# A change to a kernel

A Trainium2 kernel in Tile. Each change is traced through the code before it is run; then its result is given, and at the end why.

## The inputs

From the reference program:

~~~python
D_MODEL = 2048
BATCH = 1
SEQ = 256
DEPTH = 1
ATTN_HEADS = 16
ATTN_HEAD_DIM = D_MODEL // ATTN_HEADS
ATTN_WIDTH = ATTN_HEADS * ATTN_HEAD_DIM
DILATED_PATTERNS = ((128, 1), (512, 4), (2048, 16))
ATTN_BLOCK = 128
SSM_EXPAND = 2
SSM_INNER = SSM_EXPAND * D_MODEL
SSM_HEAD_DIM = 64
SSM_HEADS = SSM_INNER // SSM_HEAD_DIM
SSM_GROUPS = 8
SSM_STATE = 128
SSM_CONV = 4
SSM_CHUNK = 128
SSM_CONV_DIM = SSM_INNER + 2 * SSM_GROUPS * SSM_STATE
RMS_EPS = 1e-6
IN_SIZES = (ATTN_WIDTH, ATTN_WIDTH, ATTN_WIDTH, ATTN_WIDTH,
            SSM_INNER, SSM_CONV_DIM, SSM_HEADS, D_MODEL, D_MODEL)
N_IN = 4 * ATTN_WIDTH + SSM_INNER + SSM_CONV_DIM + SSM_HEADS + 2 * D_MODEL
kernel_name = 'hybrid_dilated_attn_ssd_block'
_drawn_inputs = setup_inputs
def setup_inputs(seed: int = 0) -> dict:
    key = jax.random.key(seed)
    ks = jax.random.split(key, 16)
    f32 = jnp.float32
    def dense(k, fan_in, fan_out):
        return jax.random.normal(k, (DEPTH, fan_in, fan_out), f32) * fan_in ** -0.5
    def gain(k, n):
        return 1.0 + 0.02 * jax.random.normal(k, (DEPTH, n), f32)
    x = jax.random.normal(ks[0], (BATCH, SEQ, D_MODEL), f32)
    norm_w = gain(ks[1], D_MODEL)
    w_in = dense(ks[2], D_MODEL, N_IN)
    conv_w = jax.random.normal(ks[3], (DEPTH, SSM_CONV, SSM_CONV_DIM), f32) * SSM_CONV ** -0.5
    conv_b = 0.01 * jax.random.normal(ks[4], (DEPTH, SSM_CONV_DIM), f32)
    u = jax.random.uniform(ks[5], (DEPTH, SSM_HEADS), f32)
    dt0 = jnp.exp(u * (math.log(0.1) - math.log(0.001)) + math.log(0.001))
    dt_bias = dt0 + jnp.log(-jnp.expm1(-dt0))
    a_log = jnp.log(jax.random.uniform(ks[6], (DEPTH, SSM_HEADS), f32, 1.0, 16.0))
    d_skip = gain(ks[7], SSM_HEADS)
    ssm_norm_w = gain(ks[8], SSM_INNER)
    w_attn_branch = dense(ks[9], ATTN_WIDTH, D_MODEL)
    w_ssm_branch = dense(ks[10], SSM_INNER, D_MODEL)
    w_out = dense(ks[11], D_MODEL, D_MODEL)
    final_norm_w = 1.0 + 0.02 * jax.random.normal(ks[12], (D_MODEL,), f32)
    return {'x': x, 'norm_w': norm_w, 'w_in': w_in, 'conv_w': conv_w, 'conv_b': conv_b,
            'dt_bias': dt_bias, 'a_log': a_log, 'd_skip': d_skip, 'ssm_norm_w': ssm_norm_w,
            'w_attn_branch': w_attn_branch, 'w_ssm_branch': w_ssm_branch, 'w_out': w_out,
            'final_norm_w': final_norm_w}
def setup_inputs(seed=0):
    import zlib
    import numpy as np
    out = dict(_drawn_inputs(seed))
    spreads = {}
    factors = {'norm_w': 3.446,
     'conv_b': 27.121,
     'd_skip': 64.0,
     'ssm_norm_w': 28.607,
     'final_norm_w': 8.424}
    for name, (base, spread) in spreads.items():
        noise = np.random.default_rng([zlib.crc32(name.encode()), seed]).standard_normal(out[name].shape)
        drawn = base * np.exp(spread * noise) if base else spread * noise
        out[name] = jnp.asarray(drawn.astype(out[name].dtype))
    for name, factor in factors.items():
        out[name] = (out[name] * factor).astype(out[name].dtype)
    return out
~~~

## The kernel

This version passes the check below. Parts that the changes do not touch are left out, as marked.

~~~python
from contextlib import ExitStack, nullcontext
import numpy as np
import concourse.bass as bass
import concourse.tile as tile
from concourse import mybir
from concourse._compat import with_exitstack
F32 = mybir.dt.float32
F32R = mybir.dt.float32r
AF = mybir.ActivationFunctionType
ALU = mybir.AluOpType
PSUM = bass.MemoryType.PSUM
P = 128
S = 256
D = 2048
NH = 16
INNER = 4096
GROUPS = 8
SH = 64
EPS = 1e-6
KT = D // P
UNIT = 1024
UK = 8
UB = 2
SCALE = float(P) ** -0.5
L_AHEAD = 120
M_AHEAD = 200
T_LAGS = 1, 1
W_BUFS, H_BUFS = 5, 4
N_WARM = 4
X_CUTS = ((0, 1), (1, 2), (2, 4), (4, 6), (6, 8), (8, 10))
N_FINE = 4
N_ACT_X = 1
DT_LAG, CB_LAG, TURN_LAG, GT_LAG, Y_LAG, S_LAG, M_LAG = 2, 5, 3, 2, 11, 2, 2
Y_AFTER = 0, 0
GS_BEFORE = {0: (0, 1), 4: (2,)}
A_ORDERS = {0: (0, 1, 2, 4, 3, 6, 5, 7), 2: (0, 2, 1, 4, 3, 6, 5, 7)}
V_ORDERS = {0: (0, 1, 2, 4, 3, 5, 6, 7), 2: (0, 2, 1, 4, 3, 5, 6, 7)}
G_ORDERS = {c: (0, 2, 1, 4, 3, 5, 6, 7) for c in (0, 2)}
O_LEFT = {0: {0: (0, 3), 4: (1, 5)}, 2: {}}
O_ORDERS = {0: (0, 1, 2, 4, 3, 6, 5, 7), 2: None}
RX_UNITS = {c: 16 + c for c in range(1, 8)}
NEG = -1.0e30
S_QUADS = {
    ("ssm", 0): (5, 7, 8, 10, 11, 13), ("ssm", 2): (3, 5, 7, 8, 10, 11, 13),
    ("v", 0): (2, 4, 5, 6), ("v", 2): (2, 4, 5, 6), ("ga", 0): (2, 4, 5, 6), ("ga", 2): (2, 4, 5, 6),
    ("attn", 0): (2, 4, 6), ("attn", 2): (2, 4, 6), ("out", 0): (3, 5), ("out", 2): (3, 5),
}
SX_Y = S_QUADS[("ssm", 2)]
Y_SPARE = {q: int(q in S_QUADS[("ssm", 0)] and q in S_QUADS[("ssm", 2)]) for q in SX_Y}
SX_X = (2, 4, 5, 6)
O_BEHIND = 7, 14, 15, 17
SUMS_ATT = [(t, q) for t in [(n, c) for n in ("ga", "attn", "out") for c in (0, 2)] for q in S_QUADS[t]]
ATT_QUADS = sorted({*S_QUADS[("attn", 0)], *S_QUADS[("attn", 2)]})
SUMS_SSM = [(t, q) for t in (("ssm", 0), ("ssm", 2), ("v", 0), ("v", 2)) for q in S_QUADS[t]]
SUM_UNITS = 2, 9, 16
LEFT_EVERY, ATT_EVERY = 11, 4
SUM_LAG = 3
OFF_Q, OFF_K, OFF_V, OFF_ZA = 0, D, 2 * D, 3 * D
OFF_ZS = 4 * D
OFF_X = OFF_ZS + INNER
OFF_B = OFF_X + INNER
OFF_C = OFF_B + GROUPS * P
OFF_DT = OFF_C + GROUPS * P
OFF_GA = OFF_DT + SH
OFF_GS = OFF_GA + D
def weight_plan():
    plan = []
    def cols(tag, src, off, n_kt):
        plan.append((tag, "a", src, off, n_kt, P))
    def rows(tag, src, off, n_kt):
        plan.append((tag, "b", src, off, n_kt, 512))
    def pair(tag, src, off, n_kt):
        plan.append((tag, "p", src, off, n_kt, 1024))
    plan.append((("first", 0), "m", "w_in", (OFF_B, OFF_C, OFF_X, OFF_ZS), KT, 512))
    plan.append((("dt", 0), "a", "w_in", OFF_DT, KT, SH))
    for g in range(GROUPS):
        for c in GS_BEFORE.get(g, ()):
            rows(("gs", c), "w_in", OFF_GS + c * 512, KT)
        if g > 0:
# ... lines 80 to 85 left out
    for c in (0, 2):
        pair(("ssm", c), "w_ssm_branch", c * 512, 2 * KT)
    for c in (0, 2):
        pair(("v", c), "w_in", OFF_V + c * 512, KT)
# ... lines 90 to 93 left out
    for c in (0, 2):
        pair(("ga", c), "w_in", OFF_GA + c * 512, KT)
    for c in (0, 2):
        pair(("attn", c), "w_attn_branch", c * 512, KT)
    for c in (0, 2):
        pair(("out", c), "w_out", c * 512, KT)
    return plan
PLAN = weight_plan()
FIRST = {}
N_UNITS = 0
# ... lines 104 to 106 left out
def lay_weights(mats):
    out = np.empty((N_UNITS, P, UNIT), np.float32)
    for tag, form, src, off, n_kt, w in PLAN:
        if form == "m":
            m = np.concatenate([mats[src][:, o : o + P] for o in off], axis=1)
        else:
            m = mats[src][:, off : off + w]
        uk = UNIT // w
        n = n_kt // uk
        if form == "p":
            m = m.reshape(n // 2, 2, P, 2, 512)
            for q in range(n // 2):
                f = FIRST[tag] + 2 * q
                if q in S_QUADS[tag]:
                    out[f] = np.concatenate([m[q, 0, :, 0], m[q, 1, :, 0]], axis=1)
                    out[f + 1] = np.concatenate([m[q, 0, :, 1], m[q, 1, :, 1]], axis=1)
                else:
                    out[f : f + 2] = m[q].reshape(2, P, UNIT)
            continue
        out[FIRST[tag] : FIRST[tag] + n] = m.reshape(n, uk, P, w).transpose(0, 2, 1, 3).reshape(n, P, UNIT)
    return out
N_PK = 16 + 4 * 48 + 48 + 32 + 32 + 2
def lay_params(norm_w, conv_w, conv_b, ssm_norm_w, d_skip, dt_bias, a_log):
    pk = np.zeros((P, N_PK), np.float32)
    pk[:, 0:16] = norm_w.reshape(16, P).T
    pk[:, 16:208] = conv_w.reshape(4, 48, P).transpose(2, 0, 1).reshape(P, 192)
    pk[:, 208:256] = conv_b.reshape(48, P).T
    pk[:, 256:288] = ssm_norm_w.reshape(32, P).T
    pk[:64, 288:320] = d_skip.reshape(32, 2)[:, 0][None, :]
    pk[64:, 288:320] = d_skip.reshape(32, 2)[:, 1][None, :]
    pk[:SH, 320] = dt_bias
    pk[:SH, 321] = a_log
    return pk
N_CST = 384 * 3 + 128 * 3
# ... lines 141 to 146 left out
    m2 = (dist >= 0) & (dist % 4 == 0)
# ... lines 148 to 160 left out
def hybrid_block(ctx: ExitStack, tc: tile.TileContext, wall, xt, x, pk_d, cst_d, fw_d, out):
# ... lines 162 to 164 left out
    lead = ctx.enter_context(tc.tile_pool(name="lead", bufs=1))
    big = ctx.enter_context(tc.tile_pool(name="big", bufs=1))
    stream = ctx.enter_context(tc.tile_pool(name="stream", bufs=4))
    cpool = ctx.enter_context(tc.tile_pool(name="const", bufs=1))
    dram = ctx.enter_context(tc.tile_pool(name="dram", bufs=1, space=bass.MemoryType.DRAM))
    ps = ctx.enter_context(tc.tile_pool(name="ps", bufs=1, space=PSUM))
    pk = lead.tile([P, N_PK], F32, name="pk", tag="pk")
    half = lead.tile([P, 2], F32, name="half", tag="half")
    a_neg = lead.tile([SH, 1], F32, name="a_neg", tag="a_neg")
    cw = lead.tile([P, 240], F32, name="cw", tag="cw")
    XT = big.tile([P, KT, 2 * S], F32R, name="XT", tag="xm")
    cst = cpool.tile([P, N_CST - 768], F32, name="cst", tag="cst")
# ... lines 177 to 182 left out
    def bank(tag, bufs, name):
        return ps.tile([P, 512], F32, name=name, tag=tag, bufs=bufs)
# ... lines 185 to 188 left out
    def behind_unit(n, f):
        on_unit.setdefault(n, []).append(f)
    def ring(name):
        return stream.tile([P, UNIT], F32, name=name, tag="w", bufs=W_BUFS)
    def spill(kept, key, name, src, shape):
        kept[key] = dram.tile([P, *shape], F32, name=name, tag=name)
        nc.sync.dma_start(kept[key], src)
    def sum_jobs(jobs, units, places):
        def get(tag, q, t, b11, behind):
            n = FIRST[tag] + 2 * q
            for dst, src in ((t, wall[n + 1]), (b11, wall[n, :, :512])):
                gp.tensor_copy(dst[:, 0:1], behind)
                nc.sync.dma_start(dst, src)
        def add(tag, q, t, b11, res, behind):
            gp.tensor_copy(res[:, 0:1], behind)
            ve.tensor_tensor(res[:, :512], t[:, :512], b11, ALU.subtract)
            ve.tensor_tensor(res[:, 512:], t[:, 512:], res[:, :512], ALU.subtract)
            spill(presum, (tag, q), f"t_{tag[0]}{tag[1]}_{q}", res, [UNIT])
# ... lines 207 to 210 left out
    def load(n, cuts=(0, UNIT)):
        if n not in loaded:
            loaded[n] = stream.tile([P, UNIT], F32, name=f"w{n}", tag="w", bufs=W_BUFS)
        for a, b in zip(cuts, cuts[1:]):
            nc.sync.dma_start(loaded[n][:, a:b], wall[n, :, a:b])
    def unit(n, shape):
# ... lines 217 to 219 left out
        h = stream.tile([P, UNIT], F32R, name=f"h{n}", tag="h", bufs=H_BUFS)
        l = stream.tile([P, UNIT], F32R, name=f"l{n}", tag="l", bufs=H_BUFS)
# ... lines 222 to 230 left out
    def split(src, hi, lo, scale=1.0):
        ac.activation(hi, src, AF.Copy, scale=scale)
        if isinstance(scale, float):
            ve.tensor_tensor(lo, src, hi.bitcast(F32), ALU.subtract)
        else:
            ve.scalar_tensor_tensor(lo, src, scale, hi.bitcast(F32), ALU.mult, ALU.subtract)
    def blocks(t, c):
        return [t[:, i, (c + j) * 512 : (c + j + 1) * 512] for i in range(2) for j in range(2)]
    def kt_of(t, kt):
        return t[kt // 8][:, kt % 8, :] if isinstance(t, list) else t[:, kt, :]
    def two_kts(t, q):
        t, q = (t[q // 4], q % 4) if isinstance(t, list) else (t, q)
        return t[:, 2 * q : 2 * q + 2, :]
    now = [0]
    due = []
    def after(ticks, f, inside=0):
        due.append((now[0] + ticks + inside / 2, f))
    def run_due(until):
        while True:
            ready = [d for d in due if d[0] <= until]
            if not ready:
                break
            d = min(ready, key=lambda e: e[0])
            due.remove(d)
            d[1]()
    def tick(final=False):
        now[0] += 1
        run_due(float("inf") if final else now[0])
    def gemm_a(tag, xs_of, acc=None):
        tick()
        name = f"{tag[0]}{tag[1]}"
# ... lines 262 to 272 left out
    def gemm_dt(src):
# ... lines 274 to 280 left out
        for u, tag in enumerate("hl"):
            hl = stream.tile([P, UNIT], F32R, name=f"{tag}{n}", tag=tag, bufs=H_BUFS)
# ... lines 283 to 293 left out
        return acc
    def project(tag, acc=None):
        return gemm_a(tag, lambda kt: XT[:, kt, :], acc)
    def gemm_first(tag, prepare, load_on):
        name = f"{tag[0]}{tag[1]}"
        accs = [bank("g", 4, f"ps_{name}_{j}") for j in range(4)]
        for u in range(KT // UB):
# ... lines 301 to 306 left out
            for kk in range(UB):
                kt = u * UB + kk
                m = kt_of(yT, kt)
                for j, acc in enumerate(accs):
                    js = slice(j * P, (j + 1) * P)
                    pe.matmul(acc, h[:, kk, js], m, start=(kt == 0), stop=False)
                    pe.matmul(acc[:, S:], l[:, kk, js], m[:, :S], start=False, stop=(kt == KT - 1))
        return accs
    def evac(acc, out_ap, name, scale=1.0):
        lo = ev.tile([P, S], F32, name=f"lo_{name}", tag="lo", bufs=2)
        ac.activation(lo, acc[:, S:], AF.Copy, scale=scale)
        if scale == 1.0:
            ve.tensor_tensor(out_ap, acc[:, :S], lo, ALU.add)
        else:
            ve.scalar_tensor_tensor(out_ap, acc[:, :S], scale, lo, ALU.mult, ALU.add)
    def th_tile(name):
        if ev is ssm_pool[0]:
            return ev.tile([P, S], F32, name=f"th_{name}", tag="th", bufs=2)
        return lead.tile([P, S], F32, name=f"th_{name}", tag="pk")
    def half_silu(h, out_ap, name):
        th = th_tile(name)
        ac.activation(th, h, AF.Tanh)
        ve.scalar_tensor_tensor(out_ap, th, 1.0, h, ALU.add, ALU.mult)
    def gemm_b(tag, x_of, acc="g"):
        name = f"{tag[0]}{tag[1]}"
        accs = [bank(acc, 4 if acc == "g" else 2, f"ps_{name}_{i}") for i in range(2)]
        for u in range(KT // UB):
            if u % 2 == 0:
                tick()
            h, l = unit(FIRST[tag] + u, (UB, 512))
            for kk in range(UB):
                kt = u * UB + kk
                x = x_of(kt)
                for i in range(2):
                    xh = x[:, i * P : (i + 1) * P]
                    xl = x[:, S + i * P : S + (i + 1) * P]
                    pe.matmul(accs[i], xh, h[:, kk], start=(kt == 0), stop=False)
                    pe.matmul(accs[i], xh, l[:, kk], start=False, stop=False)
                    pe.matmul(accs[i], xl, h[:, kk], start=False, stop=(kt == KT - 1))
        return accs
    def keep_left(key, x, spare, t):
        sx = t.bitcast(F32R).rearrange("p (e n s) -> p e n s", e=2, n=4)[:, :, spare:]
        turn_x(sx, t.rearrange("p (n m) -> p n m", n=2), x, spare)
        spill(lefts, key, f"sxd_{key[0]}{key[1]}", sx.bitcast(F32), [2, 4 - spare, P])
    def plain_unit(tag, q):
        return FIRST[tag] + 2 * max(n for n in range(q + 1) if n not in S_QUADS[tag])
    def new_sx(pool, bufs, spare, name):
        return pool.tile([P, 2, 4 - spare, P], F32R, name=f"sx_{name}", tag=f"sx{spare}", bufs=bufs)
    def fetch_left(kept, pool, bufs, key, x, spare, u):
        def get(behind):
            sx = new_sx(pool, bufs, spare, f"{key[0]}{key[1]}")
            gp.tensor_copy(sx[:, 0, 0, 0:1], behind)
            nc.sync.dma_start(sx.bitcast(F32), lefts[key])
            kept[key[1]] = left_parts(sx, x, spare)
        behind_unit(u, get)
    def left_parts(sx, x, spare):
        parts = [(sx[:, 0, n], sx[:, 1, n]) for n in range(4 - spare)]
        return [(x[:, 0, P:S], x[:, 0, S + P :])] + parts if spare else parts
    def turn_x(sx, temp, x, spare=0):
        a = temp[:, 0].rearrange("p (k i s) -> p k i s", k=2, i=2)
# ... lines 367 to 369 left out
        a11, a21, a12, a22 = a[:, 0, 0], a[:, 0, 1], a[:, 1, 0], a[:, 1, 1]
        ve.tensor_tensor(s[:, 0], a21, a22, ALU.add)
        ve.tensor_tensor(s[:, 1], a21, a11, ALU.subtract)
        ve.tensor_tensor(s[:, 2], s[:, 0], a11, ALU.subtract)
        ve.tensor_tensor(s[:, 3], a12, s[:, 2], ALU.subtract)
        if spare:
            split(s[:, 0], x[:, 0, P:S], x[:, 0, S + P :])
        split(s[:, spare:], sx[:, 0], sx[:, 1])
        return left_parts(sx, x, spare)
    def gemm_pair(tag, x_of, n_kt, sxs, swap, extra={}, close=1, order=None):
        name = f"{tag[0]}{tag[1]}"
        quads = S_QUADS[tag]
        n_q = n_kt // 2
        first = FIRST[tag]
        tags = ("g", "g", "g", "g"), ("m1", "m1", "m2", "m2")
        e_tags, p_tags = tags[::-1] if swap else tags
        def banks(ts, s):
            return [bank(t, 4 if t == "g" else 2, f"{s}_{name}_{n}") for n, t in enumerate(ts)]
        def triple(acc, xh, xl, h, l, start, stop):
            pe.matmul(acc, xh, h, start=start, stop=False)
            pe.matmul(acc, xh, l, start=False, stop=False)
            pe.matmul(acc, xl, h, start=False, stop=stop)
        es = banks(e_tags, "ps")
        prods = []
        order = order or range(n_q)
        seven = [q for q in order if q in quads]
        for at, q in enumerate(order):
            tick()
            for f in extra.get(q, ()):
                f()
            ks = [x_of(2 * q + k) for k in range(2)]
            a = [[(x[:, i * P : (i + 1) * P], x[:, S + i * P : S + (i + 1) * P]) for x in ks] for i in range(2)]
            n = first + 2 * q
            if q not in quads:
                ready = [] if at <= n_q - close else ready
                ready += [(a, k, *unit(n + k, (2, 512))) for k in range(2)]
                if n_q - close <= at < n_q - 1:
                    continue
                steps = [(e, i, c) for e in ready for i in range(2) for c in range(2)]
                if at == n_q - 1:
                    steps.sort(key=lambda s: s[1:])
                for e, i, c in steps:
                    ae, k, h, l = e
                    triple(
                        es[2 * i + c], *ae[i][k], h[:, c], l[:, c],
                        start=(at == 0 and k == 0), stop=(at == n_q - 1 and e is ready[-1]),
                    )
                continue
            if not prods:
                prods = banks(p_tags, "pp")
            made = (tag, q) in presum
            wa, wb = ring(f"wa{n}"), ring(f"wb{n}")
            nc.sync.dma_start(wa, wall[n])
            if made:
                wt = ring(f"wt{n}")
                nc.sync.dma_start(wt, presum[tag, q])
                nc.sync.dma_start(wb[:, 512:], wall[n + 1, :, 512:])
            else:
                wt = wb
                nc.sync.dma_start(wb, wall[n + 1])
            def hl(where, suffix, tags, bufs):
                return [
                    where.tile([P, UNIT], F32R, name=f"{t}{suffix}{n}", tag=t, bufs=bufs) for t in tags
                ]
            def part(src, h, l):
                ac.activation(h, src, AF.Copy)
                ve.tensor_tensor(l, src, h.bitcast(F32), ALU.subtract)
            two = lambda t: t.rearrange("p (k m) -> p k m", k=2)
            with tc.high_priority(L_AHEAD):
                if not made:
                    ve.tensor_tensor(wt[:, :512], wt[:, :512], wa[:, :512], ALU.subtract)
                ha, la = hl(stream, "a", "hl", H_BUFS)
                part(wa, ha, la)
                hc, lc = hl(stream, "c", "hl", H_BUFS)
                part(wb[:, 512:], hc[:, :512], lc[:, :512])
                if not made:
                    ve.tensor_tensor(wt[:, 512:], wt[:, 512:], wt[:, :512], ALU.subtract)
                t2 = wt[:, 512:].unsqueeze(1).to_broadcast([P, 2, 512])
                ve.tensor_tensor(two(wa), two(wa), t2, ALU.subtract)
                ht, lt = hl(mul, "t", ("ht", "lt"), 2)
                part(wt, ht, lt)
                hu, lu = hl(mul, "u", ("ht", "lt"), 2)
                part(wa, hu, lu)
            sx = sxs[q]
            lo, hi = slice(0, 512), slice(512, 1024)
            go, end = q == seven[0], q == seven[-1]
            for acc, x, h, l, cs, own in (
                (prods[0], a[0][0], ha, la, lo, True),
                (es[0], a[0][1], ha, la, hi, False),
                (es[1], sx[3], hc, lc, lo, False),
                (prods[1], sx[0], ht, lt, lo, True),
                (prods[2], sx[2], ht, lt, hi, True),
                (prods[3], sx[1], hu, lu, lo, True),
                (es[2], a[1][1], hu, lu, hi, False),
            ):
                triple(acc, *x, h[:, cs], l[:, cs], start=(own and go), stop=(own and end))
        return es, prods
    def fold(prods, dst):
        d11, d12, d21, d22 = dst
        p1, p5, p6, p7 = prods
        ac.activation(d11, p1, AF.Copy)
        ac.activation(d22, p5, AF.Copy)
        ve.tensor_tensor(d12, p6, d11, ALU.add)
        ve.tensor_tensor(d21, p7, d12, ALU.add)
        ve.tensor_tensor(d12, d12, d22, ALU.add)
        ve.tensor_tensor(d22, d21, d22, ALU.add)
    def gates(tag, th, src, scales=(0.5, 0.5)):
        accs = gemm_b(tag, lambda kt: kt_of(src, kt))
        for i in range(2):
            ac.activation(th[:, i, tag[1] * 512 : tag[1] * 512 + 512], accs[i], AF.Tanh, scale=scales[i])
    def rsqrt_rows(sums, n, name):
        var = lead.tile([P, 2], F32, name=f"var_{name}", tag="var", bufs=1)
        ve.tensor_scalar(var, sums, 1.0 / n, EPS, ALU.mult, ALU.add)
        r = lead.tile([P, 2], F32, name=f"r_{name}", tag="rr", bufs=1)
        gp.tensor_tensor(r, var, half, ALU.pow)
        hr = lead.tile([P, 2], F32, name=f"hr_{name}", tag="hr", bufs=1)
        ve.tensor_scalar(hr, r, 0.5, None, ALU.mult)
        return r, hr
    def spread(r, name):
        diag = ev.tile([P, S], F32, name=f"diag_{name}", tag="eh", bufs=2)
        rb = bank("m2", 2, f"rb_{name}")
        for i in range(2):
            ve.tensor_scalar(diag[:, i * P : (i + 1) * P], ident, r[:, i : i + 1], None, ALU.mult)
            pe.matmul(rb[:, i * P : (i + 1) * P], ones, diag[:, i * P : (i + 1) * P], start=True, stop=True)
        return rb
    xr = big.tile([P, KT, S], F32, name="xr", tag="yo1a")
    early = big.tile([P, 13, S], F32, name="early", tag="yo1b")
    dts, rx = early[:SH, :12, :], early[:, 12, :]
    def half_kts(name, tag):
        return big.tile([P, KT // 2, 2 * S], F32R, name=name, tag=tag)
    yT = [half_kts(f"yT{n}", f"yo0{n}") for n in "ab"]
    ssq = cpool.tile([P, 2, S], F32, name="ssq", tag="ssq")
    ve.memset(ssq, 0.0)
# ... lines 503 to 505 left out
    th_s = big.tile([P, 2, D], F32, name="th_s", tag="sgs")
    nc.sync.dma_start(pk[:, :KT], pk_d[:, :KT])
    for n, (a, b) in enumerate(X_CUTS):
        (nc.scalar if n < N_ACT_X else nc.sync).dma_start(xr[:, a:b, :], xt[:, a:b, :])
        if n < 2:
            load(0, (n * UNIT // 2, (n + 1) * UNIT // 2))
        elif n < 5:
            load(n - 1)
    ac.activation(a_neg, half[:SH, 0:1], AF.Exp)
    def split_x(kt):
        split(xr[:, kt], kt_of(yT, kt)[:, :S], kt_of(yT, kt)[:, S:], scale=pk[:, kt : kt + 1])
    def fetch(dst, src, behind):
        gp.tensor_copy(dst[:, 0:1], behind)
        nc.sync.dma_start(dst, src)
    def load_behind(n, behind):
        loaded[n] = ring(f"w{n}")
        fetch(loaded[n], wall[n], behind)
    behind_unit(0, lambda behind: load_behind(4, behind))
    def load_on(u):
        if u:
            load(u + 4)
        if u < 3:
            nc.sync.dma_start(xr[:, 2 * u + 10 : 2 * u + 12, :], xt[:, 2 * u + 10 : 2 * u + 12, :])
        if u == 3:
            nc.sync.dma_start(pk[:, KT:], pk_d[:, KT:])
    def x_block(n):
        return th_s[:, n // 2, n % 2 * D // 2 : (n % 2 + 1) * D // 2]
    def fetch_x(n, behind):
        fetch(x_block(n), x[n // 2 * P : (n // 2 + 1) * P, n % 2 * D // 2 : (n % 2 + 1) * D // 2], behind)
# ... lines 535 to 539 left out
    def later_rx(n):
        def copy(behind):
            rx_of[n] = rxs[:, n]
            gp.tensor_copy(rx_of[n][:, 0:1], behind)
            gp.tensor_copy(rx_of[n], rx)
        return copy
    def norm_x(c):
        cs = slice(2 * c, 2 * c + 2)
        r = rx_of.get(c, rx)
        ve.tensor_tensor(xr[:, cs], xr[:, cs], r.unsqueeze(1).to_broadcast([P, 2, S]), ALU.mult)
        for kt in range(2 * c, 2 * c + 2):
            split(xr[:, kt], XT[:, kt, :S], XT[:, kt, S:], scale=pk[:, kt : kt + 1])
    acum_d = dram.tile([SH, S], F32, name="acum_d", tag="acum_d")
    with tc.tile_pool(name="ssm", bufs=2) as sp:
        ev = sp
        ssm_pool.append(sp)
        for tag in ("lo", "eh", "th"):
            sp.tile([P, S], F32, name=f"first_{tag}", tag=tag, bufs=2)
        rxs = sp.tile([P, 12, S], F32, name="rxs", tag="gt", bufs=1)
        dtT = sp.tile([P, 2, SH], F32, name="dtT", tag="dtT", bufs=1)
        acT = sp.tile([P, 2, SH], F32, name="acT", tag="acT", bufs=1)
        crT = sp.tile([P, SH], F32, name="crT", tag="crT", bufs=1)
        part = sp.tile([P, 4], F32, name="part", tag="part", bufs=1)
        sums = sp.tile([P, 2], F32, name="sums", tag="sums", bufs=1)
        sp.tile([P, 16], F32, name="line_s", tag="line", bufs=1)
        def dt_sum(acc):
            hx, lx = dts[:, 6, :], dts[:, 7, :]
            ac.activation(hx, acc[:SH, S:], AF.Copy)
            ac.activation(lx, acc[SH:, :S], AF.Copy)
            ve.tensor_tensor(hx, acc[:SH, :S], hx, ALU.add)
            ve.tensor_tensor(hx, hx, lx, ALU.add)
        def dt_chain():
            used = []
            def tmp():
                used.append(0)
                return dts[:, len(used) - 1, :]
# ... lines 576 to 600 left out
        def dt_turn(dt, ac_t):
            tp = bank("m1", 2, "dt_tp")
            for i, src in enumerate((dt, ac_t)):
                for c in range(2):
                    o = (2 * i + c) * SH
                    pe.transpose(tp[:, o : o + SH], src[:, c * P : (c + 1) * P], ident[:SH, :SH])
            ve.tensor_copy(dtT, tp[:, 0:128].rearrange("p (c h) -> p c h", c=2))
            ve.tensor_copy(acT, tp[:, 128:256].rearrange("p (c h) -> p c h", c=2))
            lastb = bank("m2", 2, "lastb")
            pe.matmul(lastb[:, :SH], sel, acT[:, 0], start=True, stop=True)
            ve.tensor_tensor(crT, lastb[:, :SH], acT[:, 0], ALU.subtract)
        def collect(acc, name):
            raw = sp.tile([P, 260], F32, name=f"raw_{name}", tag="raw", bufs=3)
            gp.memset(raw[:, 0:4], 0.0)
            evac(acc, raw[:, 4:], name)
            return raw
        def conv(raw, ct, out_ap, name, late=False):
            if late:
                ve.tensor_tensor(raw[:, 4:], raw[:, 4:], rx_of[7], ALU.mult)
            h = ev.tile([P, S], F32, name=f"cv_{name}", tag="eh", bufs=2)
            ac.activation(h, raw[:, 4:], AF.Identity, scale=cw[:, 144 + ct : 145 + ct], bias=cw[:, 192 + ct : 193 + ct])
            for k in range(3):
                ve.scalar_tensor_tensor(
                    h, raw[:, 1 + k : 1 + k + S], cw[:, 48 * k + ct : 48 * k + ct + 1], h, ALU.mult, ALU.add
                )
            half_silu(h, out_ap, name)
        def make_cb(g, bt, ct_, cb):
            p = bank("m1", 2, f"cbp{g}")
            pe.matmul(p[:, :S], bt[:, :P], ct_, start=True, stop=True)
            pe.matmul(p[:, S : S + P], bt[:, P:], ct_[:, P:], start=True, stop=True)
            ve.tensor_tensor(cb, p[:, :384], mask3, ALU.mult)
        def decays(g, i, cb, state):
            if i == 0:
                state["gt"] = sp.tile([P, 8, 384], F32, name=f"gt{g}", tag="gt", bufs=1)
            t = 4 * g + i
            acb = sp.tile([P, 2, S], F32, name=f"acb{t}", tag="acb", bufs=1)
# ... lines 637 to 651 left out
        def turn(g, state):
            state["xdt"] = sp.tile([P, 2, 2, 4, 64], F32, name=f"xdt{g}", tag="xdt", bufs=1)
# ... lines 654 to 684 left out
        def gather(u, yp, xs, zs):
            if True:
                y1 = sp.tile([P, 2, S], F32, name=f"y1_{u}", tag="y1", bufs=1)
# ... lines 688 to 700 left out
        def new_group(g):
            return (
                sp.tile([P, S], F32, name=f"bt{g}", tag="bt", bufs=1),
                sp.tile([P, S], F32, name=f"ct{g}", tag="ct", bufs=1),
                sp.tile([P, 384], F32, name=f"cb{g}", tag="cb", bufs=2),
            )
        def new_pair(u, name):
            return sp.tile([P, 2, S], F32, name=f"{name}{u}", tag=name, bufs=4)
# ... lines 709 to 716 left out
        def find_r():
            for n in range(4):
                ac.activation(x_block(n), x_block(n), AF.Square, accum_out=part[:, n : n + 1])
            ve.tensor_tensor(sums, part[:, 0:4:2], part[:, 1:4:2], ALU.add)
            r, hr = rsqrt_rows(sums, D, "x")
            hr_x.extend(hr[:, i : i + 1] for i in range(2))
            ve.tensor_copy(rx, spread(r, "x")[:, :S])
            ve.tensor_scalar(cw, pk[:, 16:256], 0.5, None, ALU.mult)
        def finish_z0():
            ve.tensor_tensor(zh0, zh0, rx_of[7], ALU.mult)
            half_silu(zh0, zh0, "z0")
# ... lines 728 to 740 left out
        for c in GS_BEFORE[0]:
            gates(("gs", c), th_s, yT, hr_x)
        sums_at = big.tile([P, 4, UNIT], F32, name="sums_at", tag="yo1b")
        at = sums_at[:, 3]
# ... lines 745 to 749 left out
        def left_x(q, behind):
            gp.tensor_copy(at[:, 0:1], behind)
            keep_left(("x", q), two_kts(XT, q), 0, at)
        for n, q in enumerate(SX_X):
            behind_unit(begin + 3 + n * LEFT_EVERY, lambda behind, q=q: left_x(q, behind))
        for g in range(GROUPS):
            if g:
                for c in GS_BEFORE.get(g, ()):
                    gates(("gs", c), th_s, XT)
                group = new_group(g)
                conv(collect(project(("B", g)), f"B{g}"), 32 + g, group[0], f"B{g}")
                conv(collect(project(("C", g)), f"C{g}"), 40 + g, group[1], f"C{g}")
                after(CB_LAG, lambda a=(g, *group): make_cb(*a), 1)
            cb = group[2]
            state = {"xs": [first["xs"]], "zs": [first["zs"]]} if g == 0 else {"xs": [], "zs": []}
            for t in range(max(4 * g, 1), 4 * g + 4):
                u, i = divmod(t, 2)
# ... lines 767 to 769 left out
                if t % 4 == 3:
                    gate = 4 * len(GS_BEFORE.get(g + 1, ()))
                    after(TURN_LAG + gate * 3 // 4, lambda a=(g, state): turn(*a))
                    y_lag = Y_LAG + gate
                    for k in range(4):
                        after(GT_LAG + k if k < 3 else y_lag - 2, lambda a=(g, k, cb, state): decays(*a))
                    after(y_lag, lambda a=(g, state): scan(*a), 1)
                    for q in (2 * g, 2 * g + 1):
                        if q in SX_Y:
                            after(
                                y_lag + 2 + Y_AFTER[1] + q % 2 * 3,
                                lambda q=q, g=g: keep_left(
                                    ("y", q), two_kts(yT, q), Y_SPARE[q], at if g < 6 else ring(f"sxt_y{q}")
                                ),
                            )
# ... lines 785 to 788 left out
                zh = ev.tile([P, S], F32, name=f"zh{t}", tag="eh", bufs=2)
                evac(acc, zh, f"z{t}", scale=0.5)
                half_silu(zh, state["zs"][-1][:, i], f"z{t}")
        gates(("gs", 3), th_s, XT)
        tick(final=True)
    mul = ctx.enter_context(tc.tile_pool(name="mul", bufs=1))
    def scale_gate():
        tot = bank("m1", 2, "tot_y")
        for i in range(2):
            for n in range(2):
                pe.matmul(
                    tot[:, 2 * i : 2 * i + 2], ssq[:, n, i * P : (i + 1) * P], ones[:, 0:2],
                    start=(n == 0), stop=(n == 1),
                )
        _, hr = rsqrt_rows(tot[:, 0:4:2], INNER, "y")
        for i in range(2):
            ac.activation(th_s[:, i], th_s[:, i], AF.Identity, scale=hr[:, i : i + 1], bias=hr[:, i : i + 1])
    xk = ctx.enter_context(tc.tile_pool(name="xk", bufs=1))
    sx_of_x = {}
    for n, q in enumerate(SX_X[:1]):
        fetch_left(sx_of_x, xk, 1, ("x", q), two_kts(XT, q), 0, FIRST[("ssm", 2)] + 24 + 4 * n)
    with tc.tile_pool(name="xp", bufs=1) as xp:
        sxs = {}
        for q in SX_Y:
            fetch_left(sxs, xp, sum(s == Y_SPARE[q] for s in Y_SPARE.values()), ("y", q), two_kts(yT, q), Y_SPARE[q], plain_unit(("ssm", 0), q - 3 if q in S_QUADS[("ssm", 0)] else 12))
        for c in (0, 2):
            es, prods = gemm_pair(
                ("ssm", c), lambda kt: kt_of(yT, kt), 2 * KT, sxs, c == 2, {} if c else {2: [scale_gate]}
            )
            tmp = [mul.tile([P, UNIT], F32, name=f"tmp_{t}{c}", tag=t, bufs=2) for t in ("ht", "lt")]
            dst = [t[:, n * 512 : n * 512 + 512] for t in tmp for n in range(2)]
            fold(prods, dst)
            for d, e, g in zip(dst, es, blocks(th_s, c)):
                ve.tensor_tensor(d, e, d, ALU.add)
                ve.tensor_tensor(g, g, d, ALU.mult)
    def open_gate(c, es, prods):
        dst = blocks(th_a, c)
        fold(prods, dst)
        for d, e in zip(dst, es):
            ve.tensor_tensor(d, e, d, ALU.add)
            ac.activation(d, d, AF.Tanh, scale=0.5)
    vt = big.tile([P, 2, D], F32, name="vt", tag="yo1a")
    th_a = big.tile([P, 2, D], F32, name="th_a", tag="yo1b")
    xl = ctx.enter_context(tc.tile_pool(name="xl", bufs=1))
    dc = xl.tile([P, 768], F32, name="dc", tag="dc")
    dist_c, count_c = dc[:, :384], dc[:, 384:]
    behind_unit(FIRST[("v", 2)] + 1, lambda behind: fetch(dc, cst_d[:, :768], behind))
    if True:
        for n, q in enumerate(SX_X[1:]):
            fetch_left(sx_of_x, xl, len(SX_X) - 1, ("x", q), two_kts(XT, q), 0, FIRST[("v", 0)] + 1 + n)
        for c in (0, 2):
            es, prods = gemm_pair(("v", c), lambda kt: XT[:, kt, :], KT, sx_of_x, c == 2, order=V_ORDERS[c])
            dst = blocks(vt, c)
            fold(prods, dst)
            for d, e in zip(dst, es):
                ve.tensor_tensor(d, e, d, ALU.add)
    sx_of_o = {}
    with tc.tile_pool(name="att", bufs=2) as ap:
        ev = ap
        oaT = [half_kts("oaTa", "yo0a")]
        def scores(h, q, k, p):
            sps = bank("m1", 2, f"sps{h}")
            pe.matmul(sps[:, :P], q[:, :P], k[:, :P], start=True, stop=True)
            pe.matmul(sps[:, P:384], q[:, P:], k, start=True, stop=True)
            t = cpool.tile([P, 384], F32, name=f"t{h}", tag="ssq")
            slope = 2.0 ** (-8.0 * (h + 1) / NH)
            ve.scalar_tensor_tensor(t, dist_c, slope / SCALE, sps[:, :384], ALU.mult, ALU.add)
            st = ap.tile([P, 8], F32, name=f"st{h}", tag="st", bufs=1)
            parts = ((0, P), (P, 384))
            for i, (a, b) in enumerate(parts):
                ve.tensor_reduce(st[:, i : i + 1], t[:, a:b], mybir.AxisListType.X, ALU.max)
            ve.tensor_scalar(st[:, 2:4], st[:, 0:2], -SCALE, None, ALU.mult)
            for i, (a, b) in enumerate(parts):
                ac.activation(p[:, a:b], t[:, a:b], AF.Exp, scale=SCALE, bias=st[:, 2 + i : 3 + i])
# ... lines 863 to 868 left out
            for i, (a, b) in enumerate(parts):
                ve.tensor_scalar(p[:, a:b], p[:, a:b], st[:, 6 + i : 7 + i], None, ALU.mult)
        def turn_p(h, p, pT):
            tps = bank("m1", 2, f"ptp{h}")
            for i in range(3):
                pe.transpose(tps[:, i * P : (i + 1) * P], p[:, i * P : (i + 1) * P], ident)
            ac.activation(pT, tps[:, :384], AF.Copy)
        def mix(h, pT, za):
            ops = bank("m2", 2, f"ops{h}")
            o = za
            hs = slice(h * P, (h + 1) * P)
            pe.matmul(ops[:, :S], vt[:, 0, hs], pT[:, :S], start=True, stop=False)
            pe.matmul(ops[:, P:S], vt[:, 1, hs], pT[:, S:384], start=False, stop=True)
            ve.tensor_tensor(o, ops[:, :S], za, ALU.mult)
            if h == 8:
                oaT.append(half_kts("oaTb", "yo0b"))
            split(o, kt_of(oaT, h)[:, :S], kt_of(oaT, h)[:, S:])
            q = h // 2
            if h % 2 == 1 and q in ATT_QUADS:
                keep_left(("o", q), two_kts(oaT, q), 0, mul.tile([P, UNIT], F32, name=f"sxt_o{q}", tag="ht", bufs=2))
# ... lines 889 to 895 left out
        for h in range(NH):
            q, k = (ap.tile([P, S], F32, name=f"{n}T{h}", tag=f"{n}T", bufs=2) for n in "qk")
            for n, d in (("q", q), ("k", k)):
                evac(project((n, h)), d, f"{n}{h}")
            p = ap.tile([P, 384], F32, name=f"p{h}", tag="p", bufs=2)
            pT = ap.tile([P, 384], F32, name=f"pT{h}", tag="pT", bufs=1)
            za = ap.tile([P, S], F32, name=f"za{h}", tag="za", bufs=3)
            after(S_LAG + (6, 4, 2)[max(h - 13, 0)], lambda a=(h, pT, za): mix(*a))
            after(S_LAG + (3 if h < 15 else 1), lambda a=(h, p, pT): turn_p(*a))
            after(S_LAG + (h == 0), lambda a=(h, q, k, p): scores(*a))
            zh = ev.tile([P, S], F32, name=f"zah{h}", tag="eh", bufs=2)
            evac(project(("za", h)), zh, f"za{h}", scale=0.5)
            half_silu(zh, za, f"za{h}")
        for n, q in enumerate(ATT_QUADS):
            fetch_left(
                sx_of_o, xl if n else xk, max(1, n and len(SX_X) - 1), ("o", q), two_kts(oaT, q), 0, FIRST[("ga", 2)] + O_BEHIND[n]
            )
        for c in (0, 2):
            es, prods = gemm_pair(("ga", c), lambda kt: XT[:, kt, :], KT, sx_of_x, c == 2, order=G_ORDERS[c])
            open_gate(c, es, prods)
        tick(final=True)
    with tc.tile_pool(name="fin", bufs=2) as fp:
        fin = vt
        def turn_m(c, pair, b):
            tp = bank(b, 4 if b == "g" else 2, f"mtp{c}{pair}")
            for kk in range(2):
                for i in range(2):
                    o = c * 512 + (2 * pair + kk) * P
                    pe.transpose(tp[:, kk * S + i * P : kk * S + (i + 1) * P], th_s[:, i, o : o + P], ident)
            ks = slice(4 * c + 2 * pair, 4 * c + 2 * pair + 2)
            split(tp.rearrange("p (k s) -> p k s", k=2), mT[:, ks, :S], mT[:, ks, S:])
        def merge(c, i, acc):
            cs = slice(c * 512, (c + 1) * 512)
            ta, ts = th_a[:, i, cs], th_s[:, i, cs]
            ve.scalar_tensor_tensor(ta, ta, 1.0, acc, ALU.add, ALU.mult)
            ve.scalar_tensor_tensor(ts, ta, 0.5, ts, ALU.mult, ALU.add)
        def attend(c):
            es, prods = gemm_pair(("attn", c), lambda kt: kt_of(oaT, kt), KT, sx_of_o, c == 2, order=A_ORDERS[c])
            dst = blocks(vt, c)
            with tc.high_priority(M_AHEAD) if c else nullcontext():
                fold(prods, dst)
                for n in (0, 2, 1, 3):
                    ve.tensor_tensor(dst[n], es[n], dst[n], ALU.add)
                    merge(c + n % 2, n // 2, dst[n])
        attend(0)
        mT = big.tile([P, KT, 2 * S], F32R, name="mT", tag="xm")
        for n in range(4):
            after(T_LAGS[n // 2], lambda a=(n // 2, n % 2, "g"): turn_m(*a))
        attend(2)
        for n in range(4):
            after(M_LAG + 1 + n // 2, lambda a=(2 + n // 2, n % 2, ("m1", "m2")[n % 2]): turn_m(*a))
        for n in range(4):
            i, cs = n // 2, slice(n % 2 * UNIT, (n % 2 + 1) * UNIT)
            behind_unit(
                FIRST[("out", 0)] + (1, 3, 5, 8)[n],
                lambda behind, i=i, cs=cs: fetch(fin[:, i, cs], x[i * P : (i + 1) * P, cs], behind),
            )
        fw = big.tile([P, D], F32, name="fw", tag="yo0b")
        behind_unit(FIRST[("out", 0)] + 12, lambda behind: fetch(fw, fw_d.partition_broadcast(P), behind))
        fs = fp.tile([P, 2, 64], F32, name="fs", tag="fs", bufs=1)
        spare = big.tile([P, 8, 512], F32, name="spare", tag="yo0a")
        sxs = {}
        def left_m(n, q):
            both = int(q in S_QUADS[("out", 0)])
            sxs[q] = turn_x(new_sx(fp, 1 + both, both, f"m{q}"), spare[:, 4 + 2 * n : 6 + 2 * n], two_kts(mT, q), both)
        for c0 in (0, 2):
            es, prods = gemm_pair(
                ("out", c0), lambda kt: mT[:, kt, :], KT, sxs, c0 == 2,
                {q: [lambda a=a: left_m(*a)] for q, a in O_LEFT[c0].items()},
                2 if c0 else 1, O_ORDERS[c0],
            )
            fold(prods, [spare[:, n] for n in range(4)])
            for i in range(2):
                fc = fin[:, i, c0 * 512 : c0 * 512 + 1024]
                ve.tensor_tensor(fc, fc, spare[:, 2 * i : 2 * i + 2].rearrange("p n m -> p (n m)"), ALU.add)
            for i in range(2):
                f = fs[:, i, :8]
                for c, acc in zip((c0, c0 + 1), es[2 * i : 2 * i + 2]):
                    cs = slice(c * 512, (c + 1) * 512)
                    y = fp.tile([P, 512], F32, name=f"y{c}{i}", tag="y", bufs=2)
                    ve.tensor_tensor(y, fin[:, i, cs], acc, ALU.add)
                    ac.activation(acc, y, AF.Square, scale=float(D) ** -0.5, accum_out=f[:, c : c + 1])
                    ve.tensor_tensor(fin[:, i, cs], y, fw[:, cs], ALU.mult)
                    if c == 2:
                        gp.tensor_tensor(f[:, 4:5], f[:, 0:1], f[:, 1:2], ALU.add)
                        gp.tensor_tensor(f[:, 4:5], f[:, 4:5], f[:, 2:3], ALU.add)
                        gp.tensor_scalar(f[:, 5:6], f[:, 4:5], EPS, None, ALU.add)
                    if c == 3:
                        gp.tensor_tensor(f[:, 6:7], f[:, 3:4], f[:, 5:6], ALU.add)
                        gp.tensor_tensor(f[:, 7:8], f[:, 6:7], half[:, 0:1], ALU.pow)
        for i in range(2):
            r = fs[:, i, 7:8]
            for c in range(4):
                cs = slice(c * 512, (c + 1) * 512)
                if c == 0 or (c == 3 and i == 0):
                    ac.activation(fin[:, i, cs], fin[:, i, cs], AF.Copy, scale=r)
                else:
                    ve.tensor_scalar(fin[:, i, cs], fin[:, i, cs], r, None, ALU.mult)
                queue = nc.scalar if c % 2 == 0 else nc.sync
                queue.dma_start(out[i * P : (i + 1) * P, cs], fin[:, i, cs])
def kernel(x, norm_w, w_in, conv_w, conv_b, dt_bias, a_log, d_skip, ssm_norm_w,
           w_attn_branch, w_ssm_branch, w_out, final_norm_w):
# ... lines 998 to 1007 left out
    arrays = {
        "wall": lay_weights(mats),
        "xt": np.ascontiguousarray(x2.T.reshape(KT, P, S).transpose(1, 0, 2)),
        "x": x2,
# ... lines 1012 to 1016 left out
    args = [
        nc.dram_tensor(f"in_{n}", a.shape, mybir.dt.from_np(a.dtype), kind="ExternalInput").ap()
        for n, a in arrays.items()
    ]
    out = nc.dram_tensor("out_0", (S, D), F32, kind="ExternalOutput").ap()
# ... lines 1022 to 1026 left out
~~~

## The check

Each version is built for the chip and then run in the instruction-level simulator with its race detector on. The run must end, and the outputs must be finite and agree with the reference within bounds. A version can fail by a data race, a semaphore race, a deadlock, NaN or inf, wrong values, a read of memory that it has not written, or a refusal by the build. The simulator fills memory that was never written with NaN and refuses most reads of bytes that still belong to an earlier tile. Tile gives a tile its slot at its first write; tiles of one tag take their slots in the order in which the code first writes them, while other ready work may be reordered; a deadlock over slots is found when the kernel is built.

## Change 1, to the kernel above

~~~diff
--- before.py
+++ after.py
@@ -55,6 +55,8 @@
 SUM_UNITS = 2, 9, 16
 LEFT_EVERY, ATT_EVERY = 11, 4
 SUM_LAG = 3
+ROOM_SSM = 4
+GA_TICKS = 6
 OFF_Q, OFF_K, OFF_V, OFF_ZA = 0, D, 2 * D, 3 * D
 OFF_ZS = 4 * D
 OFF_X = OFF_ZS + INNER
@@ -376,7 +378,8 @@
             split(s[:, 0], x[:, 0, P:S], x[:, 0, S + P :])
         split(s[:, spare:], sx[:, 0], sx[:, 1])
         return left_parts(sx, x, spare)
-    def gemm_pair(tag, x_of, n_kt, sxs, swap, extra={}, close=1, order=None):
+    seats = {}
+    def gemm_pair(tag, x_of, n_kt, sxs, swap, extra={}, close=1, order=None, room={}):
         name = f"{tag[0]}{tag[1]}"
         quads = S_QUADS[tag]
         n_q = n_kt // 2
@@ -418,15 +421,22 @@
             if not prods:
                 prods = banks(p_tags, "pp")
             made = (tag, q) in presum
-            wa, wb = ring(f"wa{n}"), ring(f"wb{n}")
+            def place(kind):
+                if not room.get(kind):
+                    t = ring(f"{kind}{n}")
+                    return t[:, 512:] if kind == "wc" else t
+                seats[kind] = seats.get(kind, -1) + 1
+                return room[kind][seats[kind] % len(room[kind])]
+            wa = ring(f"wa{n}")
             nc.sync.dma_start(wa, wall[n])
             if made:
-                wt = ring(f"wt{n}")
+                wt, wc = place("wt"), place("wc")
                 nc.sync.dma_start(wt, presum[tag, q])
-                nc.sync.dma_start(wb[:, 512:], wall[n + 1, :, 512:])
+                nc.sync.dma_start(wc, wall[n + 1, :, 512:])
             else:
-                wt = wb
-                nc.sync.dma_start(wb, wall[n + 1])
+                wt = ring(f"wb{n}")
+                wc = wt[:, 512:]
+                nc.sync.dma_start(wt, wall[n + 1])
             def hl(where, suffix, tags, bufs):
                 return [
                     where.tile([P, UNIT], F32R, name=f"{t}{suffix}{n}", tag=t, bufs=bufs) for t in tags
@@ -441,7 +451,7 @@
                 ha, la = hl(stream, "a", "hl", H_BUFS)
                 part(wa, ha, la)
                 hc, lc = hl(stream, "c", "hl", H_BUFS)
-                part(wb[:, 512:], hc[:, :512], lc[:, :512])
+                part(wc, hc[:, :512], lc[:, :512])
                 if not made:
                     ve.tensor_tensor(wt[:, 512:], wt[:, 512:], wt[:, :512], ALU.subtract)
                 t2 = wt[:, 512:].unsqueeze(1).to_broadcast([P, 2, 512])
@@ -807,13 +817,21 @@
     sx_of_x = {}
     for n, q in enumerate(SX_X[:1]):
         fetch_left(sx_of_x, xk, 1, ("x", q), two_kts(XT, q), 0, FIRST[("ssm", 2)] + 24 + 4 * n)
+    def room_of(t, n_wt, n_wc):
+        t = t.rearrange("p (n m) -> p n m", m=512)
+        return {
+            "wt": [t[:, 2 * n : 2 * n + 2].rearrange("p n m -> p (n m)") for n in range(n_wt)],
+            "wc": [t[:, 2 * n_wt + n] for n in range(n_wc)],
+        }
     with tc.tile_pool(name="xp", bufs=1) as xp:
         sxs = {}
+        ssm_room = room_of(xp.tile([P, ROOM_SSM * 512], F32, name="room_s", tag="room"), 0, ROOM_SSM)
         for q in SX_Y:
             fetch_left(sxs, xp, sum(s == Y_SPARE[q] for s in Y_SPARE.values()), ("y", q), two_kts(yT, q), Y_SPARE[q], plain_unit(("ssm", 0), q - 3 if q in S_QUADS[("ssm", 0)] else 12))
         for c in (0, 2):
             es, prods = gemm_pair(
-                ("ssm", c), lambda kt: kt_of(yT, kt), 2 * KT, sxs, c == 2, {} if c else {2: [scale_gate]}
+                ("ssm", c), lambda kt: kt_of(yT, kt), 2 * KT, sxs, c == 2, {} if c else {2: [scale_gate]},
+                room=ssm_room,
             )
             tmp = [mul.tile([P, UNIT], F32, name=f"tmp_{t}{c}", tag=t, bufs=2) for t in ("ht", "lt")]
             dst = [t[:, n * 512 : n * 512 + 512] for t in tmp for n in range(2)]
@@ -833,11 +851,14 @@
     dc = xl.tile([P, 768], F32, name="dc", tag="dc")
     dist_c, count_c = dc[:, :384], dc[:, 384:]
     behind_unit(FIRST[("v", 2)] + 1, lambda behind: fetch(dc, cst_d[:, :768], behind))
+    room = room_of(big.tile([P, 6 * 512], F32, name="room_v", tag="yo0a"), 2, 2)
     if True:
         for n, q in enumerate(SX_X[1:]):
             fetch_left(sx_of_x, xl, len(SX_X) - 1, ("x", q), two_kts(XT, q), 0, FIRST[("v", 0)] + 1 + n)
         for c in (0, 2):
-            es, prods = gemm_pair(("v", c), lambda kt: XT[:, kt, :], KT, sx_of_x, c == 2, order=V_ORDERS[c])
+            es, prods = gemm_pair(
+                ("v", c), lambda kt: XT[:, kt, :], KT, sx_of_x, c == 2, order=V_ORDERS[c], room=room
+            )
             dst = blocks(vt, c)
             fold(prods, dst)
             for d, e in zip(dst, es):
@@ -910,12 +931,20 @@
             fetch_left(
                 sx_of_o, xl if n else xk, max(1, n and len(SX_X) - 1), ("o", q), two_kts(oaT, q), 0, FIRST[("ga", 2)] + O_BEHIND[n]
             )
+        room = {}
+        def room_g():
+            room.update(room_of(big.tile([P, 6 * 512], F32, name="room_g", tag="yo1a"), 2, 2))
+        after(GA_TICKS, room_g)
         for c in (0, 2):
-            es, prods = gemm_pair(("ga", c), lambda kt: XT[:, kt, :], KT, sx_of_x, c == 2, order=G_ORDERS[c])
+            es, prods = gemm_pair(
+                ("ga", c), lambda kt: XT[:, kt, :], KT, sx_of_x, c == 2, order=G_ORDERS[c], room=room
+            )
             open_gate(c, es, prods)
         tick(final=True)
     with tc.tile_pool(name="fin", bufs=2) as fp:
-        fin = vt
+        fin = big.tile([P, 2, D], F32, name="fin", tag="yo1a")
+        mT = big.tile([P, KT, 2 * S], F32R, name="mT", tag="xm")
+        room = room_of(mT[:, 10:].rearrange("p n m -> p (n m)").bitcast(F32), 2, 2)
         def turn_m(c, pair, b):
             tp = bank(b, 4 if b == "g" else 2, f"mtp{c}{pair}")
             for kk in range(2):
@@ -930,15 +959,16 @@
             ve.scalar_tensor_tensor(ta, ta, 1.0, acc, ALU.add, ALU.mult)
             ve.scalar_tensor_tensor(ts, ta, 0.5, ts, ALU.mult, ALU.add)
         def attend(c):
-            es, prods = gemm_pair(("attn", c), lambda kt: kt_of(oaT, kt), KT, sx_of_o, c == 2, order=A_ORDERS[c])
-            dst = blocks(vt, c)
+            es, prods = gemm_pair(
+                ("attn", c), lambda kt: kt_of(oaT, kt), KT, sx_of_o, c == 2, order=A_ORDERS[c]
+            )
+            dst = blocks(fin, c)
             with tc.high_priority(M_AHEAD) if c else nullcontext():
                 fold(prods, dst)
                 for n in (0, 2, 1, 3):
                     ve.tensor_tensor(dst[n], es[n], dst[n], ALU.add)
                     merge(c + n % 2, n // 2, dst[n])
         attend(0)
-        mT = big.tile([P, KT, 2 * S], F32R, name="mT", tag="xm")
         for n in range(4):
             after(T_LAGS[n // 2], lambda a=(n // 2, n % 2, "g"): turn_m(*a))
         attend(2)
@@ -954,6 +984,7 @@
         behind_unit(FIRST[("out", 0)] + 12, lambda behind: fetch(fw, fw_d.partition_broadcast(P), behind))
         fs = fp.tile([P, 2, 64], F32, name="fs", tag="fs", bufs=1)
         spare = big.tile([P, 8, 512], F32, name="spare", tag="yo0a")
+        out_room = room_of(big.tile([P, 6 * 512], F32, name="room_o", tag="yo1b"), 2, 2)
         sxs = {}
         def left_m(n, q):
             both = int(q in S_QUADS[("out", 0)])
@@ -962,7 +993,7 @@
             es, prods = gemm_pair(
                 ("out", c0), lambda kt: mT[:, kt, :], KT, sxs, c0 == 2,
                 {q: [lambda a=a: left_m(*a)] for q, a in O_LEFT[c0].items()},
-                2 if c0 else 1, O_ORDERS[c0],
+                2 if c0 else 1, O_ORDERS[c0], out_room,
             )
             fold(prods, [spare[:, n] for n in range(4)])
             for i in range(2):
~~~

### Trace

1. Hunks in order.
   - Constants `ROOM_SSM = 4`, `GA_TICKS = 6`.
   - `seats` dict; `gemm_pair` gains a ninth parameter `room={}`.
   - In the `made` branch, `wt` and the 512-wide `wc` come from `place`; the other branch keeps one ring tile. Tag "w" is used less.
   - `part(wb[:, 512:], ...)` becomes `part(wc, ...)`.
   - `room_of`; `room_s`, 4*512 F32, pool `xp`, passed to ssm.
   - `room_v`, 6*512 F32, tag "yo0a", passed to v.
   - `room_g`, tag "yo1a", made by `after(GA_TICKS, room_g)`, passed to ga.
   - `fin` becomes its own tile in "yo1a"; `mT` ("xm") is declared earlier; a view of `mT[:, 10:]` is made.
   - `attend` folds into `fin` and passes no room.
   - `room_o`, tag "yo1b", passed to out.

2. `place`, made branch. ssm: `room_of(..., 0, ROOM_SSM)` gives `"wt": []` and four `wc` views `t[:, n]` of [P, 512]. `not room.get("wt")` is true, so `wt` is a ring tile. `wc` seats run 0, 1, 2, 3, 0, ... by `seats[kind] % 4`. For v the count continues modulo 2. The DMA source `wall[n + 1, :, 512:]` is [P, 512], matching both a room view and `ring(...)[:, 512:]`. `hc[:, :512]` also matches. Does any later line read the dropped `wb`? After the split, only `wt`, `wa`, `ha..lu` are used, and `t2` reads `wt[:, 512:]`. In the non-made branch `wt = ring(f"wb{n}")` is fully loaded and `wc` is its upper half, as `wb` was. This closes at `part(wc, ...)`.

3. Reuse of a seat. With two `wt` seats in v, the third made quad writes seat 0 by `nc.sync.dma_start(wt, presum[tag, q])` while the first quad's `part(wt, ht, lt)` and the `t2` subtract may be pending. These are accesses to overlapping bytes of one tile, and Tile records WAR and inserts the wait. The DMA then waits for the ACT and DVE readers. No code inside a critical section bypasses that. The readers feed only `ht`, `lt` and `wa`, and do not wait for the later DMA, so no cycle forms.

4. SBUF growth in `xp`. New: 8192 B. xp before: `Y_SPARE` is 1 for q 5, 7, 8, 10, 11, 13, so sx1 is 6*2*3*128*4 = 18432 B; q = 3 gives sx0 4096 B. New xp total: 30720 B. The pools beneath it (lead, big, stream, const, mul, xk) also stand under the attention phase. There `xl` holds dc 3072 + sx0 3*4096 = 15360 B, and `att` holds q 2048, k 2048, p 3072, pT 1536, za 3072, lo (2) 2048, eh (2) 2048, st at least 32 B: 15904 B. Sum 31264 B, above 30720 B. `xl` is entered after `xp` closes. The count of the beneath part, about 191.5 KiB, plus 22 KiB was already over 208 KiB in the passing code, so the allocator's limit is not 208 here. The passing attention phase bounds the new peak from above. The shared tags hold 16 KiB slots and receive 12 KiB rooms, so big does not grow. Space closes.

5. "yo0a": `yT[0]`, `room_v`, `oaTa`, `spare`. Is `yT[0]` read in the code after `room_v` is first written? ssm reads kt 0..7 in q 0..3 of both passes; both passes are emitted before `("v", 0)`. `room_v` is first written at q = 2, the second of `V_ORDERS[0]`. Its last use is in v pass 2. `oaTa` is first written by `mix` of head 0, later. First writes keep the declared order, and the wait on yT's release depends on PE work already emitted. Closed.

6. "yo1a": `xr`, `yT[2]`, `vt`, `room_g`, `fin`. Does a `mix` read `vt` after `room_g`'s first write? Let T be the tick count when head 15 registers its work. mix(15) is due T + S_LAG + 2 = T+4. T14 = T-3, so mix(14) is due T-3+6 = T+3; mix(13) is due T-6+8 = T+2. The `za` projection ticks to T+1, where `after(6, room_g)` sets T+7. ga pass 0 ticks T+2 (at 0), T+3, T+4 (mix 15), T+5, T+6, T+7 (at 5, q = 5). So the q = 2 and q = 4 quads see `room` empty and use the ring. At q = 5 `tick()` fills the same dict object before `place` reads it. All mixes are emitted three ticks earlier.

7. Does the closure `room_g` find the right `room`? It looks up the function's variable when called, in ga pass 0. `room = room_of(mT...)` comes after `tick(final=True)`. Inside `gemm_pair` the parameter refers to the same dict. Closed.

8. Can the wait on vt's release lock the sync queue? The DMA into `room_g` waits for mix(15)'s matmuls and their inputs: `pT`, from heads whose loads and spills are emitted before it. The `L_AHEAD` block raises DVE and ACT readers of `wt`, but each depends on that DMA, so none is placed before it. No edge goes backwards.

9. `fin`: first written by `fold(prods, blocks(fin, 0))`, after every ga quad has read `room_g`. `blocks` at c = 0 and c = 2 covers all four 512-column blocks for both rows. `merge` reads `dst[n]` only after `es[n]` is added. `fetch(fin[:, i, cs], x...)` then overwrites it, ordered after merge by the WAR dependency, and the later `fc` add reads fetched bytes. Nothing reads `vt` past mix: `attend` now names `fin`.

10. `mT` is declared early, but takes its slot at turn_m's write, after ga's last XT reads. The view `mT[:, 10:]` is [P, 6, 512], contiguous, merging to 3072 elements and splitting to six blocks; F32R to F32 is the same size. `attend` does not pass `room`, so nothing writes through the view; its made quads use the ring for `wt` and `wc`, three ring tiles as before.

11. "yo1b": `early`, `sums_at`, `yT[3]`, `th_a`, `room_o`. The last reader of `th_a` is `merge` in `attend(2)`, emitted in the call itself. The later `turn_m` calls read `th_s`. `room_o` is first written at the first made out quad. `out_room` sits in ninth position, matching `room`. It needs 12 KiB of the 16 KiB slot. `spare` is in another tag. Closed.

12. The hidden lines of `unit`, `sum_jobs` and the attention sum places are left out. They may add users of `th_a` or the ring, but are unchanged, and no printed line conflicts.

13. Operands: rooms are written by DMA and read in SBUF by ACT and DVE in F32; GpSimd and PSUM gain nothing. For the weights, matmuls still read only the F32R `h`/`l` tiles. PSUM banks and tags are untouched.

14. Weighing: the riskiest new access is the DMA into `room_g` over `vt`'s bytes; T+7 against mix(15)'s T+4 closes it. The `xp` sum is bounded by the attention phase. No fault was found, so the forecast is a pass.

Verdict before the run: it passes the check (chance of passing: 86 in 100).

### Result

The version deadlocked.

~~~text
DeadlockException: Deadlock detected!
Tile room_g_11737 (needed by I-11741, InstDMACopy from kernel.py::435) is waiting for a slot of tag 'yo1a' of pool 'big' (bufs=1); all of that tag's slots are held by vt_7772.
Tile room_o_12928 (needed by I-13140, InstDMACopy from kernel.py::435) is waiting for a slot of tag 'yo1b' of pool 'big' (bufs=1); all of that tag's slots are held by th_a_7773.
Tile ops15_11615 (needed by I-11616, InstMatmult from kernel.py::901) is waiting for a slot of tag 'm2' of pool 'ps' (bufs=2); all of that tag's slots are held by pp_ga0_2_11569, pp_ga0_3_11570.
Tile w402_11882 (needed by I-11883, InstDMACopy from kernel.py::217) is waiting for a slot of tag 'w' of pool 'stream' (bufs=5); all of that tag's slots are held by w399_11822, w400_11828, w401_11876, wa395_11738, wa397_11780.
If the tiles on a line above must be live at the same time, raise bufs= for their tag or give some of them another tag.
  line 1053, in kernel: with tile.TileContext(nc, schedule_with_timeline_sim=True) as tc:
~~~

## Trying a fix

Step 6 counts mix(15) at T+4 and room_g at T+7, but compares only emission order. The message shows ops15 waiting for an m2 bank held by pp_ga0_2 and pp_ga0_3. In ga pass 0, order (0, 2, ...) makes prods at the second tick, T+3, before mix(15); only fold, after all eight quads, frees them. Quads 5 and 6 (wa395, wa397) now load wt into room_g, which needs vt's slot, and vt waits for mix(15). So room_g waits for vt, vt for ops15, ops15 for fold, and fold for room_g. GA_TICKS = 6 set this off. The room_o and w402 lines are later work held up behind this cycle. A repair must first write room_g only after that fold is emitted. With GA_TICKS = 9 it lands at T+10, the first tick of ga pass 2, leaving the attention schedule untouched. Elsewhere, room_v and room_o follow the last calls that use their slots' old tiles.

~~~diff
--- before.py
+++ after.py
@@ -57,5 +57,5 @@
 SUM_LAG = 3
 ROOM_SSM = 4
-GA_TICKS = 6
+GA_TICKS = 9
 OFF_Q, OFF_K, OFF_V, OFF_ZA = 0, D, 2 * D, 3 * D
 OFF_ZS = 4 * D
~~~

All four made quads of ga pass 0 use the ring, so fold can free both m2 banks, mix(15) can run, and vt is released. Pass 2 then takes room_g at q = 2, with all those steps emitted before it. The ring in pass 0 carries the same three tiles per made quad as in the passing kernel. No space is added. The remaining risk is a second fault, hidden so far, in room_g against fin or in room_o; the printed order shows none. Chance of passing: 85 in 100.

The patched version passed the check.

The run confirms that delaying `room_g` removes the deadlock; the patched version was not run on a chip. The patch cures the fault and gives up part of the change: the quads q = 5 and q = 6 of ga pass 0 go back to the ring. Emitting head 15's `turn_p` and `mix` before that pass's `prods` is another place to mend, untested, so the fix's "must" was too strict: the first write of `room_g` need not follow the `fold` if `mix` no longer waits for it. That all four quads of the pass are made ones rests on left-out lines, where the presums are placed; the message shows only that a quad of that pass reached `room_g`. "ga pass 2" is the second pass, c = 2.

## Why change 1 failed

The deciding rule comes from the check's description and the message: slots of one tag are granted in the order in which the code first writes their tiles, and each is held until its tile's uses end. A tile that is emitted earlier can therefore still be waiting for a slot. Before the change this wait was harmless: head 15's `mix` could wait for the pass's `fold`, because no quad of that pass needed the bytes of `vt`.

On a chip. The build stops while the instructions are being ordered, so no program exists and nothing reaches a chip.

The trace in hindsight. Step 8 went wrong: "No edge goes backwards". It counted `pT` among the inputs of head 15's matmuls but left out their output tile, `bank("m2", 2, f"ops{h}")`. Step 6 had T+3, T+4 and T+7 right, yet took emission order as enough: "All mixes are emitted three ticks earlier". Asking who held "m2" at T+4 would have shown it.

Step 13's "PSUM banks and tags are untouched" is true of the diff, but the new SBUF wait turned an old PSUM wait into a cycle.

Step 4's "about 191.5 KiB" and its conclusion about the limit rest on no printed sum. Its comparison of 30720 B with 31264 B stands. Step 5 miscounted when it called q = 2 "the second of `V_ORDERS[0]`": that order is `(0, 1, 2, 4, 3, 5, 6, 7)`, so q = 2 is the third, which does not change its conclusion. Step 14 repeated step 6's error: "T+7 against mix(15)'s T+4 closes it" again rests on emission order alone.

To carry over. When a change reuses an SBUF slot in the middle of a PSUM accumulation, list every slot that the old tile's last reader still needs, its PSUM output included. Check that none is held by tiles whose release depends on the new write.
